# A change to a kernel

A Trainium2 kernel in raw Bass. Each change is traced through the code before it is run; then its result is given, and at the end why.

## The inputs

From the reference program:

~~~python
D_MODEL = 2048
BATCH = 1
SEQ = 256
DEPTH = 2
HEAD_DIM = 64
BLOCK = 128
WINDOW = 128
A_HEADS = D_MODEL // HEAD_DIM
A_KV_HEADS = 4
A_GROUP = A_HEADS // A_KV_HEADS
A_Q_DIM = A_HEADS * HEAD_DIM
A_KV_DIM = A_KV_HEADS * HEAD_DIM
B_HEADS = D_MODEL // HEAD_DIM
B_DIM = B_HEADS * HEAD_DIM
REL_BUCKETS = 32
REL_MAX_DIST = 128
D_FF = 5632
CONV_WIDTH = 3
LN_EPS = 1e-5
ALPHA = (2 * DEPTH) ** 0.25
BETA = (8 * DEPTH) ** -0.25
SCALE = HEAD_DIM ** -0.5
N_A_LAYERS = (DEPTH + 1) // 2
N_B_LAYERS = DEPTH // 2
kernel_name = 'hybrid_swa_sink_fox_convffn_deepnorm'
_drawn_inputs = setup_inputs
def setup_inputs(seed: int = 0) -> dict:
    key = jax.random.key(seed)
    ks = jax.random.split(key, 20)
    nrm = jax.random.normal
    f32 = jnp.float32
    x = nrm(ks[0], (BATCH, SEQ, D_MODEL), f32)
    din = D_MODEL ** -0.5
    a_w_qkv = jnp.concatenate([
        nrm(ks[1], (N_A_LAYERS, D_MODEL, A_Q_DIM), f32) * din,
        nrm(ks[2], (N_A_LAYERS, D_MODEL, A_KV_DIM), f32) * din,
        nrm(ks[3], (N_A_LAYERS, D_MODEL, A_KV_DIM), f32) * (din * BETA)], axis=-1)
    a_w_o = nrm(ks[4], (N_A_LAYERS, A_Q_DIM, D_MODEL), f32) * (A_Q_DIM ** -0.5 * BETA)
    a_sinks = nrm(ks[5], (N_A_LAYERS, A_HEADS), f32) * 0.5
    rel_bias = nrm(ks[6], (REL_BUCKETS, A_HEADS), f32) * 0.5
    b_w_qkvf = jnp.concatenate([
        nrm(ks[7], (N_B_LAYERS, D_MODEL, B_DIM), f32) * din,
        nrm(ks[8], (N_B_LAYERS, D_MODEL, B_DIM), f32) * din,
        nrm(ks[9], (N_B_LAYERS, D_MODEL, B_DIM), f32) * (din * BETA),
        nrm(ks[10], (N_B_LAYERS, D_MODEL, B_HEADS), f32) * (din * 0.5)], axis=-1)
    b_f_bias = 3.0 + 0.5 * nrm(ks[11], (N_B_LAYERS, B_HEADS), f32)
    b_w_o = nrm(ks[12], (N_B_LAYERS, B_DIM, D_MODEL), f32) * (B_DIM ** -0.5 * BETA)
    ffn_w_up = nrm(ks[13], (DEPTH, D_MODEL, 2 * D_FF), f32) * (din * BETA)
    ffn_conv_w = nrm(ks[14], (DEPTH, CONV_WIDTH, 2 * D_FF), f32) * (CONV_WIDTH ** -0.5)
    ffn_conv_b = nrm(ks[15], (DEPTH, 2 * D_FF), f32) * 0.02
    ffn_w_down = nrm(ks[16], (DEPTH, D_FF, D_MODEL), f32) * (D_FF ** -0.5 * BETA)
    ln_g = 1.0 + 0.02 * nrm(ks[17], (DEPTH, 2, D_MODEL), f32)
    ln_b = 0.02 * nrm(ks[18], (DEPTH, 2, D_MODEL), f32)
    return {'x': x, 'a_w_qkv': a_w_qkv, 'a_w_o': a_w_o, 'a_sinks': a_sinks, 'rel_bias': rel_bias,
            'b_w_qkvf': b_w_qkvf, 'b_f_bias': b_f_bias, 'b_w_o': b_w_o,
            'ffn_w_up': ffn_w_up, 'ffn_conv_w': ffn_conv_w, 'ffn_conv_b': ffn_conv_b,
            'ffn_w_down': ffn_w_down, 'ln_g': ln_g, 'ln_b': ln_b}
def setup_inputs(seed=0):
    import zlib
    import numpy as np
    out = dict(_drawn_inputs(seed))
    spreads = {}
    factors = {'a_sinks': 30.76, 'rel_bias': 3.714, 'b_f_bias': 34.2, 'ffn_conv_b': 8.0}
    for name, (base, spread) in spreads.items():
        noise = np.random.default_rng([zlib.crc32(name.encode()), seed]).standard_normal(out[name].shape)
        drawn = base * np.exp(spread * noise) if base else spread * noise
        out[name] = __import__('jax').numpy.asarray(drawn.astype(out[name].dtype))
    for name, factor in factors.items():
        out[name] = (out[name] * factor).astype(out[name].dtype)
    return out
~~~

## The kernel

This version passes the check below. Parts that the changes do not touch are left out, as marked.

~~~python
import math
from contextlib import ExitStack
import concourse.bass as bass
from concourse import mybir
FP32 = mybir.dt.float32
F32R = mybir.dt.float32r
ALU = mybir.AluOpType
ACT = mybir.ActivationFunctionType
P = 128
D = 2048
SEQ = 256
MT = SEQ // P
DEPTH = 2
HD = 64
HEADS = D // HD
KV_HEADS = 4
BUCKETS = 32
MAX_DIST = 128
D_FF = 5632
COLS = 512
KT = D // P
FT = D_FF // P
HG = 8
GROUPS = HEADS // HG
UP_PAIRS = D_FF // COLS
# ... lines 26 to 31 stand in the diff
GP_COLS = slice(3 * COLS, D)
MASKED = -3.0e38
SPAN = 3 * P
FIRST_STEP = 3
STEPS = HG + 3
KC = KT // 2
FC = FT // 2
CH_A_KV = 0
CH_A_Q = CH_A_KV + KC
CH_O = [CH_A_Q + GROUPS * KC]
CH_UP = [CH_O[0] + OUT_GROUPS * KC]
CH_DOWN = [CH_UP[0] + 2 * UP_PAIRS * KC]
CH_B = CH_DOWN[0] + OUT_GROUPS * FC
CH_O.append(CH_B + 3 * GROUPS * KC)
CH_UP.append(CH_O[1] + OUT_GROUPS * KC)
CH_DOWN.append(CH_UP[1] + 2 * UP_PAIRS * KC)
CH_END = CH_DOWN[1] + OUT_GROUPS * FC
# ... lines 49 to 51 left out
TURN_O = [(TURN_A_QT + GROUPS, TURN_A_Q + GROUPS)]
# ... lines 53 to 55 left out
TURN_O.append((TURN_B[0] + 3 * GROUPS, TURN_B[1] + 2 * GROUPS))
# ... lines 57 to 59 left out
TT_UP = [TT_A + 1 + GROUPS]
TT_B = TT_UP[0] + 2 * UP_PAIRS
TT_UP.append(TT_B + 2 * GROUPS)
LATE = KT - KT // GROUPS
OUT_DONE = 2 * KT - KT // GROUPS
# ... lines 65 to 72 left out
        self.eng, self.sem, self.base, self.n = eng, sem, 0, 0
# ... lines 74 to 83 left out
def trunk(nc, x, a_w_qkv, a_w_o, a_sinks, rel_bias, b_w_qkvf, b_f_bias, b_w_o,
          ffn_w_up, ffn_conv_w, ffn_conv_b, ffn_w_down, ln_g, ln_b, out):
    ctx = ExitStack()
    with ctx:
        def sb(name, shape, dt=FP32, where=ctx):
            return where.enter_context(nc.sbuf_tensor(name, shape, dt))
        def sem(name):
            return ctx.enter_context(nc.semaphore(name))
        res = sb("res", [P, MT, D])
        raw = sb("raw", [P, RING, 2, COLS])
        w_hi = sb("w_hi", [P, RING, 2, COLS], F32R)
        w_lo = sb("w_lo", [P, RING, 2, COLS], F32R)
        tok = sb("tok", [P, MT, COLS])
        cg = sb("cg", [P, 4, SEQ])
        cu = sb("cu", [P, 4, SEQ])
        lnp = sb("lnp", [P, 2, COLS])
        ident = sb("ident", [P, P])
        lncol = sb("lncol", [P, 2, DEPTH, 2, KT])
        convcol = sb("convcol", [P, DEPTH, 4, 2 * FT])
        cw = sb("cw", [P, 2, 4, 4])
        stats = sb("stats", [P, MT, OUT_GROUPS, 6])
# ... lines 105 to 108 left out
        mark = sb("mark", [P, HG])
        nmr = sb("nmr", [P, MT])
        with ExitStack() as first:
            xh = sb("xh", [P, KT, SEQ], F32R, first)
# ... lines 113 to 116 left out
        with ExitStack() as mix:
            oh = sb("oh", [P, KT, SEQ], F32R, mix)
            ol = sb("ol", [P, KT, SEQ], F32R, mix)
            bias = sb("bias", [P, HG, SPAN], FP32, mix)
            qT = sb("qT", [P, 4, SEQ], FP32, mix)
            kT = sb("kT", [P, 4, SEQ], FP32, mix)
            vv = sb("vv", [P, MT, COLS], FP32, mix)
            kTall = sb("kTall", [P, KV_HEADS, SEQ], FP32, mix)
            vall = sb("vall", [P, MT, KV_HEADS * HD], FP32, mix)
            prob = sb("prob", [P, 4, SPAN], FP32, mix)
            probT = sb("probT", [P, 2, SPAN], FP32, mix)
            onorm = sb("onorm", [P, MT, 4 * HD], FP32, mix)
            nmax = sb("nmax", [P, MT, HG], FP32, mix)
# ... lines 130 to 133 left out
            sinks = sb("sinks", [P, 2, HEADS], FP32, mix)
            sinkc = sb("sinkc", [P, 2, HG], FP32, mix)
            relT = sb("relT", [BUCKETS, HEADS], FP32, mix)
            reld = sb("reld", [HEADS, SPAN], FP32, mix)
            wf = sb("wf", [P, KT, HEADS], FP32, mix)
            wf_hi = sb("wf_hi", [P, KT, HEADS], F32R, mix)
            wf_lo = sb("wf_lo", [P, KT, HEADS], F32R, mix)
            fbc = sb("fbc", [HEADS, 1], FP32, mix)
            fs = [sb(f"fs{i}", [HEADS, SEQ], FP32, mix) for i in range(9)]
            cumq = sb("cumq", [P, MT, HEADS], FP32, mix)
        hid_h = sb("hid_h", [P, FT, SEQ], F32R)
        hid_l = sb("hid_l", [P, FT, SEQ], F32R)
        ps = ctx.enter_context(nc.psum_tensor("ps", [P, 8, COLS], FP32))
        S_BANK, O_BANK, PT_BANK, X_BANK = 4, 6, 7, 4
        rel_dram = nc.dram_tensor("rel_by_distance", (HEADS, P, SPAN), FP32).ap()
        cum_dram = nc.dram_tensor("minus_cumulated_decay", (HEADS, SEQ), FP32).ap()
# ... lines 150 to 154 left out
        chunks_used = sem("chunks_used")
        acc_free = [sem("acc_free0"), sem("acc_free1")]
        tok_turned = sem("tok_turned")
        ident_ready = sem("ident_ready")
        par_turned = sem("par_turned")
        par_ready = sem("par_ready")
        xt_turned = sem("xt_turned")
        xt_full = sem("xt_full")
        xt_high = sem("xt_high")
        xt_low = sem("xt_low")
        cols_free = sem("cols_free")
        scores_ready = sem("scores_ready")
        scores_used = sem("scores_used")
        probs_ready = sem("probs_ready")
        probsT_turned = sem("probsT_turned")
        probsT_ready = sem("probsT_ready")
        pv_done = sem("pv_done")
        o_ready = sem("o_ready")
# ... lines 173 to 178 stand in the diff
        silu_done = sem("silu_done")
        prod_ready = sem("prod_ready")
        hid_high = sem("hid_high")
        hid_low = sem("hid_low")
        cw_ready = sem("cw_ready")
        var_ready = sem("var_ready")
        sd_ready = sem("sd_ready")
        norm_ready = sem("norm_ready")
        z0_ready = sem("z0_ready")
        z1_ready = sem("z1_ready")
        res_ready = sem("res_ready")
        wf_in = sem("wf_in")
        wf_high = sem("wf_high")
        wf_low = sem("wf_low")
        fz_done = sem("fz_done")
# ... lines 194 to 200 left out
        fin_ready = sem("fin_ready")
        fin_gp = sem("fin_gp")
        full_in = sem("full_in")
        out_done = sem("out_done")
        gp_in = sem("gp_in")
        dve_own = sem("dve_own")
        act_own = sem("act_own")
        gp_own = sem("gp_own")
        block = ctx.enter_context(nc.Block())
        def k_tiles(w):
            return w.rearrange("(k p) n -> p k n", p=P)
        def bank(s, m):
            return ps[:, 2 * s + m, :]
        @block.sync
        def _(sp):
# ... lines 216 to 221 stand in the diff
                sp.dma_start(raw[:, loc % RING], w[:, 2 * c:2 * c + 2, bass.ds(col, COLS)]).then_inc(raw_in[loc % RING], 16)
            def load_group(w, col, b4, loc0, chunks):
                for c in range(chunks):
                    load_chunk(w, col, b4, loc0 + c, c)
            wa = k_tiles(a_w_qkv[0])
            wb = k_tiles(b_w_qkvf[0])
            for c in range(KC):
# ... lines 229 to 235 stand in the diff
                    with sp.Fori(0, GROUPS) as n:
                        for part in range(3):
                            load_group(wb, n * COLS + part * D, n * (3 * KC // 4) + CH_B // 4, part * KC, KC)
                wo = k_tiles((a_w_o if l == 0 else b_w_o)[0])
                for loc, (i, k) in enumerate(WOVEN_OUT[::2]):
                    load_chunk(wo, i * COLS, CH_O[l] // 4, loc, k // 2)
                for i in range(2, OUT_GROUPS):
                    load_group(wo, i * COLS, CH_O[l] // 4, i * KC, KC)
                wu = k_tiles(ffn_w_up[l])
                with sp.Fori(0, UP_PAIRS) as n:
                    for i in range(2):
                        load_group(wu, n * COLS + i * D_FF, n * (2 * KC // 4) + CH_UP[l] // 4, i * KC, KC)
                wd = k_tiles(ffn_w_down[l])
                with sp.Fori(0, OUT_GROUPS // 2) as n:
                    for i in range(2):
                        load_group(wd, n * (2 * COLS) + i * COLS, n * (2 * FC // 4) + CH_DOWN[l] // 4, i * FC, FC)
            ov = out[0].rearrange("(m p) d -> p m d", p=P)
            for i in (0, 1, 3, 2):
                if i < 3:
                    sp.wait_ge(fin_ready, 2 * i + 2)
                else:
                    sp.wait_ge(fin_gp, 2)
                sp.dma_start(ov[:, :, i * COLS:(i + 1) * COLS], res[:, :, i * COLS:(i + 1) * COLS]).then_inc(out_done, 16)
            sp.wait_ge(out_done, 64)
        @block.gpsimd
        def _(gp):
            own = Links(gp, gp_own)
            own.link(gp.memset(ident[:, :], 0.0))
            gp.affine_select(out=ident[:, :], in_=ident[:, :], compare_op=ALU.not_equal, fill=1.0, base=0,
                             pattern=[[-1, P]], channel_multiplier=1).then_inc(ident_ready, 1)
            gp.dma_start(sinks[:, 0, :], a_sinks[0:1, :].to_broadcast([P, HEADS])).then_inc(gp_in, 16)
            gp.dma_start(relT[:, :], rel_bias.rearrange("b h -> h b"), allow_slow_non_contiguous=True).then_inc(gp_in, 16)
            own.link(gp.memset(reld[:, :], MASKED))
            gp.wait_ge(gp_in, 32)
            own.link(gp.tensor_scalar(sinks[:, 1, :], sinks[:, 0, :], -1.0, None, ALU.mult))
            for b in range(BUCKETS):
                ds_ = [d for d in range(P) if bucket(d) == b]
# ... lines 273 to 283 stand in the diff
                    gp.dma_start(bias[:, :, lo:hi], bass.AP(rel_dram.tensor, off + at, [[SPAN - 1, P], [P * SPAN, HG], [1, hi - lo]])).then_inc(gp_in, 16)
                gp.wait_ge(probs_ready, n * HG)
                gp.tensor_copy(sinkc[:, :, :], sinks[:, :, bass.ds(n * HG, HG)])
                gp.wait_ge(acc_free[0], 2 * (TURN_A_KV + 2))
                gp.wait_ge(scores_ready, n * HG)
# ... lines 289 to 299 stand in the diff
                    cols = slice(i * COLS, (i + 1) * COLS)
                    gp.dma_start(lnp[:, 0, :], row_g[:, cols].to_broadcast([P, COLS])).then_inc(gp_in, 16)
                    gp.dma_start(lnp[:, 1, :], row_b[:, cols].to_broadcast([P, COLS])).then_inc(gp_in, 16)
                    loads += 32
                    gp.wait_ge(gp_in, loads)
                    gp.wait_ge(xt_turned, KC * (count + 1) + 2 * (i + 1))
                    for m in range(MT):
                        last = gp.tensor_tensor(res[:, m, cols], res[:, m, cols], lnp[:, 0, :], ALU.mult)
                    own.link(last)
                    for m in range(MT):
                        last = gp.tensor_tensor(res[:, m, cols], res[:, m, cols], lnp[:, 1, :], ALU.add)
                    last.then_inc(res_ready, 1)
                    gp.wait_ge(res_ready, 4 * count + i + 1)
                return loads
            def conv_weights(l):
                with gp.Fori(0, UP_PAIRS) as n:
# ... lines 316 to 318 left out
            gp_loads = scale_residual(0, 0, 0, gp_loads)
            gp.wait_ge(par_ready, 5)
            conv_weights(0)
            gp.wait_ge(chunks_used, CH_B)
            gp.dma_start(wf[:, :, :], k_tiles(b_w_qkvf[0])[:, :, 3 * D:3 * D + HEADS]).then_inc(wf_in, 16)
            gp.dma_start(fbc[:, :], b_f_bias.rearrange("a h -> h a"), allow_slow_non_contiguous=True).then_inc(wf_in, 16)
            gp_loads = scale_residual(0, 1, 1, gp_loads)
            gp.wait_ge(cum_ready, 1)
            gp.dma_start(cum_dram, fs[8][:, :]).then_inc(gp_in, 16)
            gp_loads += 16
            gp.wait_ge(gp_in, gp_loads)
            gp.wait_ge(cumq_ready, 1)
            with gp.Fori(0, GROUPS) as n:
                own.enter(n, 2)
                gp.wait_ge(scores_used, n * HG + GROUPS * HG)
                off = n * (HG * SEQ)
                gp.dma_start(bias[:, :, P:SPAN], bass.AP(cum_dram.tensor, off, [[0, P], [SEQ, HG], [1, 2 * P]])).then_inc(gp_in, 16)
                gp.dma_start(bias[:, :, 0:P], bass.AP(cum_dram.tensor, off, [[0, P], [SEQ, HG], [1, P]])).then_inc(gp_in, 16)
                gp.wait_ge(gp_in, n * 32 + (gp_loads + 32))
                def add_query(a, m):
                    return gp.tensor_tensor(bias[:, :, a:a + P], bias[:, :, a:a + P],
                                            cumq[:, m, bass.ds(n * HG, HG)].unsqueeze(2).to_broadcast([P, HG, P]), ALU.add)
                add_query(P, 1)
                for a in (0, 2 * P):
                    last = gp.affine_select(out=bias[:, :, a:a + P], in_=bias[:, :, a:a + P], compare_op=ALU.is_ge,
                                            fill=MASKED, base=0, pattern=[[0, HG], [-1, P]], channel_multiplier=1)
# ... lines 345 to 347 left out
                gp.sem_inc(bias_ready, 1)
                own.leave(GROUPS)
            gp_loads += 32 * GROUPS
            gp_loads = scale_residual(1, 0, 2, gp_loads)
            conv_weights(1)
            gp.wait_ge(chunks_used, CH_DOWN[1])
            for i, src in enumerate((ln_g, ln_b)):
                gp.dma_start(lnfull[:, i, :], src[1, 1:2, :].to_broadcast([P, D])).then_inc(full_in, 16)
            gp.wait_ge(full_in, 32)
            for m in range(MT):
                gp.wait_ge(z0_ready, 3 * KC + m + 1)
                own.link(gp.tensor_tensor(res[:, m, GP_COLS], res[:, m, GP_COLS], lnfull[:, 0, GP_COLS], ALU.mult))
                gp.tensor_tensor(res[:, m, GP_COLS], res[:, m, GP_COLS], lnfull[:, 1, GP_COLS], ALU.add).then_inc(fin_gp, 1)
        @block.scalar
        def _(act):
            def split(b4, loc):
                if isinstance(b4, int) and 4 * b4 + loc >= CH_END:
                    return
                act.wait_ge(raw_in[loc % RING], b4 * 16 + 16 * (loc // RING + 1))
                if not (isinstance(b4, int) and 4 * b4 + loc < RING):
                    act.wait_ge(chunks_used, b4 * 4 + (loc - RING + 1))
# ... lines 369 to 376 stand in the diff
                    split(b4, loc0)
                    loc0, count = loc0 + 1, count - 1
                if count >= 8:
                    with act.Fori(0, count // 4) as i:
                        for c in range(4):
                            split(i + (b4 + loc0 // 4), c)
                    loc0, count = loc0 + count // 4 * 4, count % 4
                for c in range(count):
                    split(b4, loc0 + c)
            def xt_evacuate(xi, l, s, g):
                if xi == 0:
                    act.wait_ge(xt_turned, g + 1)
                    src = ps[:, X_BANK + g % 4, :].rearrange("p (a t) -> p a t", a=2)
                else:
                    act.wait_ge(xt_full, KC * (xi - 1) + g + 1)
                    src = cg[:, 2 * (g % 2):2 * (g % 2) + 2, :]
                act.activation(xh[:, 2 * g:2 * g + 2, :], src, ACT.Copy).then_inc(xt_high, 1)
            def tok_copy(s, used, batch, scale=1.0):
                act.wait_ge(tok_turned, batch)
                act.wait_ge(chunks_used, used)
# ... lines 397 to 400 left out
            def attend(s, hc, sink):
                if s < HG:
# ... lines 403 to 409 left out
                    act.activation(prob[:, b, P:SPAN], prob[:, b, P:SPAN], ACT.Exp, scale=-1.0, bias=nmax[:, 1, s:s + 1],
# ... lines 411 to 422 left out
            def layer_norm(xi):
                act.wait_ge(var_ready, xi)
                act.activation(sd[:, :], var[:, :], ACT.Sqrt).then_inc(sd_ready, 1)
            def normalise(i):
                cols = slice(i * 2 * P, (i + 1) * 2 * P)
                act.activation(res[:, 0, cols], res[:, 0, cols], ACT.Identity, scale=rstd[:, 2, 0:1],
                               bias=nmr[:, 0:1]).then_inc(z0_ready, 1)
            def norm_and_first(xi, l, s):
                layer_norm(xi)
                act.wait_ge(norm_ready, xi)
                for i in range(3):
                    normalise(i)
                xt_evacuate(xi, l, s, 0)
                for i in range(3, 6):
                    normalise(i)
                xt_evacuate(xi, l, s, 1)
                for i in range(6, KC):
                    normalise(i)
            def mixer_a():
# ... lines 442 to 445 left out
                for k in slots(CH_A_Q // 4, 0):
                    if k == 0:
                        act.wait_ge(chunks_used, CH_A_Q)
# ... lines 449 to 456 left out
                def turn(n, b4, nk=KT):
                    tok_copy(1, n * KC + CH_A_Q, n + TT_A, SCALE)
                    for k in slots(b4, 0, nk):
                        if k == 2:
                            turned_copy(qT, 0, n + TT_A)
                        attention_slot(k, (n - 1) * HG, (n - 1) * 2, (n - 1) * 4, True)
                with act.Fori(0, GROUPS - 1) as i:
                    turn(i + 1, i * (KC // 4) + (CH_A_Q + KC) // 4)
                turn(GROUPS, CH_O[0] // 4, 2 * KT)
            def mixer_b():
                def turn(n, b4, first=False, nk=KT):
                    if not first:
                        act.wait_ge(pv_done, n * HG + (GROUPS - 1) * HG)
                        act.wait_ge(chunks_used, n * (3 * KC) + CH_B)
                        act.activation(vv[:, 0, :], bank(0, 0), ACT.Copy).then_inc(acc_free[0], 1)
                    for k in slots(b4, 0, nk):
                        if first:
# ... lines 474 to 479 left out
                        attention_slot(k, (n + (GROUPS - 1)) * HG, (n + (GROUPS - 1)) * 2, (n - 1) * 4, False)
                    if nk > KT:
                        return
                    tok_copy(0, n * (3 * KC) + (CH_B + KC), n * 2 + TT_B, SCALE)
                    for k in slots(b4, KC):
                        if k == 2:
                            turned_copy(qT, 0, n * 2 + TT_B)
                        if first and k == 7:
                            act.wait_ge(decay_abs, 1)
                            act.activation(fs[2][:, :], fs[1][:, :], ACT.Exp).then_inc(decay_exp, 1)
                        if first and k == 9:
# ... lines 491 to 496 left out
                turn(0, CH_B // 4, first=True)
                with act.Fori(0, GROUPS - 1) as i:
                    turn(i + 1, i * (3 * KC // 4) + (CH_B + 3 * KC) // 4)
                turn(GROUPS, CH_O[1] // 4, nk=2 * KT)
# ... lines 501 to 516 left out
            def mlp(l):
                def turn(n, b4, first=False):
                    if not first:
                        up_copy(l, n - 1)
                    for k in slots(b4, 0):
                        if first:
# ... lines 523 to 533 left out
                turn(0, CH_UP[l] // 4, first=True)
                with act.Fori(0, UP_PAIRS - 1) as i:
# ... lines 536 to 540 left out
                split_run(b4, KC + AHEAD, OUT_GROUPS * FC - KC - (AHEAD if l == DEPTH - 1 else 0))
# ... lines 542 to 545 left out
            for l in range(DEPTH):
# ... lines 547 to 551 left out
            split(0, 0)
            xt_evacuate(0, 0, 0, 1)
            for c in range(1, AHEAD):
                split(0, c)
            mixer_a()
            for l in range(DEPTH):
                if l == 1:
                    mixer_b()
                split_run(CH_O[l] // 4, 2 * KC + AHEAD, (OUT_GROUPS - 2) * KC)
# ... lines 561 to 564 left out
            layer_norm(4)
            act.wait_ge(norm_ready, 4)
            for m in range(MT):
                act.activation(res[:, m, GP_COLS], res[:, m, GP_COLS], ACT.Identity, scale=rstd[:, 2, m:m + 1],
                               bias=nmr[:, m:m + 1]).then_inc(z0_ready, 1)
        @block.vector
        def _(dve):
            own = Links(dve, dve_own)
            def split(b4, loc):
                if isinstance(b4, int) and 4 * b4 + loc >= CH_END:
                    return
                dve.wait_ge(high_ready, b4 * 4 + (loc + 1))
                if not (isinstance(b4, int) and 4 * b4 + loc < RING):
                    dve.wait_ge(chunks_used, b4 * 4 + (loc - RING + 1))
                s = loc % RING
# ... lines 580 to 588 stand in the diff
                    loc0, count = loc0 + 1, count - 1
                if count >= 8:
                    with dve.Fori(0, count // 4) as i:
                        for c in range(4):
                            split(i + (b4 + loc0 // 4), c)
                    loc0, count = loc0 + count // 4 * 4, count % 4
                for c in range(count):
                    split(b4, loc0 + c)
            def xt_evacuate(xi, l, s, g):
                if xi == 0:
                    src = ps[:, X_BANK + g % 4, :].rearrange("p (a t) -> p a t", a=2)
                else:
                    src = cg[:, 2 * (g % 2):2 * (g % 2) + 2, :]
                high = xh[:, 2 * g:2 * g + 2, :].bitcast(FP32)
                dve.wait_ge(xt_high, KC * xi + g + 1)
                dve.tensor_tensor(xl[:, 2 * g:2 * g + 2, :], src, high, ALU.subtract).then_inc(xt_low, 1)
            def xt_full_tiles(xi, l, s, g):
                dve.wait_ge(xt_turned, KC * xi + g + 1)
                if g >= 2:
                    dve.wait_ge(xt_low, KC * xi + g - 1)
# ... lines 609 to 613 left out
            def xt_next(xi, l, s, k):
                if k % 2 == 0 and k // 2 + 2 < KC:
                    if k == 0:
                        xt_full_tiles(xi, l, s, 2)
                    xt_evacuate(xi, l, s, k // 2 + 2)
                    if k // 2 + 3 < KC:
                        xt_full_tiles(xi, l, s, k // 2 + 3)
            def tok_copy(s, used, batch, scale=None):
                dve.wait_ge(tok_turned, batch)
                dve.wait_ge(chunks_used, used)
# ... lines 624 to 630 left out
            def attend(s, hc, group, sink):
                if s < HG:
# ... lines 633 to 640 left out
                    for m, (lo, hi) in enumerate(((0, P), (P, SPAN))):
# ... lines 642 to 646 left out
                if 0 <= j < HG:
# ... lines 648 to 650 left out
                    dve.tensor_copy(probT[:, j % 2, :], ps[:, PT_BANK, 0:SPAN]).then_inc(probsT_ready, 1)
            def out_norm(q, hc, quads, sink):
# ... lines 653 to 660 left out
                dve.tensor_tensor(onorm[:, :, :].rearrange("p m (j d) -> p (m j) d", d=HD),
                                  ps[:, O_BANK, :].rearrange("p (g d) -> p g d", d=HD),
                                  rden[:, q, :].unsqueeze(2).to_broadcast([P, MT * 4, HD]), ALU.mult).then_inc(o_ready, 1)
# ... lines 664 to 679 left out
            def residual(s, turn, used, n, pieces):
                dve.wait_ge(chunks_used, used)
                if pieces:
                    dve.wait_ge(res_ready, pieces)
                cols = bass.ds(n * COLS, COLS)
# ... lines 685 to 695 left out
            def out_projection(l):
                for n in range(2, OUT_GROUPS):
# ... lines 698 to 700 left out
                return out_residual(l, OUT_GROUPS - 1)
            def layer_norm(xi, last):
# ... lines 703 to 707 left out
                dve.wait_ge(sd_ready, xi)
# ... lines 709 to 713 left out
                dve.wait_ge(norm_ready, xi)
            def normalise(i):
                cols = slice(i * 2 * P, (i + 1) * 2 * P)
                dve.tensor_scalar(res[:, 1, cols], res[:, 1, cols], rstd[:, 2, 1:2], nmr[:, 1:2], ALU.mult, ALU.add)\
                   .then_inc(z1_ready, 1)
            def norm_and_first(xi, l, s, last):
                layer_norm(xi, last)
                for i in range(2):
                    normalise(i)
                xt_full_tiles(xi, l, s, 0)
                normalise(2)
                normalise(3)
                xt_evacuate(xi, l, s, 0)
                xt_full_tiles(xi, l, s, 1)
                normalise(4)
                normalise(5)
                xt_evacuate(xi, l, s, 1)
                normalise(6)
                normalise(7)
            def mixer_a():
                for k in slots(CH_A_KV // 4, 0):
                    if k % 2 == 0 and k // 2 + 2 < KC:
                        xt_evacuate(0, 0, 0, k // 2 + 2)
                    if k == 7:
                        dve.wait_ge(par_turned, 1)
                        dve.tensor_copy(lncol[:, :, :, :, :].rearrange("p a l s k -> p (a l s k)"), ps[:, 2, 0:P]).then_inc(par_ready, 1)
                        for l in range(DEPTH):
                            dve.wait_ge(par_turned, l + 2)
                            dve.tensor_copy(convcol[:, l].rearrange("p w t -> p (w t)"), ps[:, 2 + (1 + l) % 2, 0:8 * FT]).then_inc(par_ready, 2)
                for k in slots(CH_A_Q // 4, 0):
                    if k == 0:
                        dve.wait_ge(chunks_used, CH_A_Q)
# ... lines 746 to 753 left out
                def turn(n, b4, nk=KT):
                    tok_copy(1, n * KC + CH_A_Q, n + TT_A, SCALE)
                    for k in slots(b4, 0, nk):
                        if k == 2:
                            turned_copy(qT, 0, n + TT_A)
                        attention_slot(k, (n - 1) * HG, (n - 1) * 2, (n - 1) * 4, n - 1, True)
                        if k == OUT_DONE:
                            out_residual(0, 0)
                with dve.Fori(0, GROUPS - 1) as i:
                    own.enter(i, 4)
                    turn(i + 1, i * (KC // 4) + (CH_A_Q + KC) // 4)
                    own.leave(GROUPS - 1)
                turn(GROUPS, CH_O[0] // 4, 2 * KT)
            def decay(k):
                z, nabs, e, u, lnu, d, zero, cum, ncum = fs
                if k == 3:
                    dve.wait_ge(fz_done, 1)
                    dve.wait_ge(wf_in, 32)
                    own.link(dve.tensor_scalar(z[:, :], ps[0:HEADS, 6, 0:SEQ], fbc[:, 0:1], None, ALU.add))
# ... lines 773 to 790 left out
                if k == 13:
                    dve.wait_ge(cum_turned, 1)
                    dve.tensor_copy(cumq[:, :, :], ps[:, 7, 0:MT * HEADS].rearrange("p (m h) -> p m h", m=MT)).then_inc(cumq_ready, 1)
            def mixer_b():
                def turn(n, b4, first=False, nk=KT):
                    if not first:
                        dve.wait_ge(pv_done, n * HG + (GROUPS - 1) * HG)
                        dve.wait_ge(chunks_used, n * (3 * KC) + CH_B)
                        dve.tensor_copy(vv[:, 1, :], bank(0, 1)).then_inc(acc_free[0], 1)
                    for k in slots(b4, 0, nk):
                        if first:
# ... lines 802 to 806 left out
                        attention_slot(k, (n + (GROUPS - 1)) * HG, (n + (GROUPS - 1)) * 2, (n - 1) * 4, n + (GROUPS - 1), False)
                        if k == OUT_DONE:
                            out_residual(1, 0)
                    if nk > KT:
                        return
                    tok_copy(0, n * (3 * KC) + (CH_B + KC), n * 2 + TT_B, SCALE)
                    for k in slots(b4, KC):
                        if k == 2:
                            turned_copy(qT, 0, n * 2 + TT_B)
                        if first:
# ... lines 817 to 821 left out
                turn(0, CH_B // 4, first=True)
                with dve.Fori(0, GROUPS - 1) as i:
                    own.enter(i, 2)
                    turn(i + 1, i * (3 * KC // 4) + (CH_B + 3 * KC) // 4)
                    own.leave(GROUPS - 1)
                turn(GROUPS, CH_O[1] // 4, nk=2 * KT)
# ... lines 828 to 852 left out
            def mlp(l):
                def turn(n, b4, first=False):
                    if not first:
                        up_copy(l, n - 1)
                    for k in slots(b4, 0):
                        if first:
                            xt_next(1 + 2 * l, l, 0, k)
                        else:
                            up_finish(k, l, n - 1)
                    tok_copy(0, n * (2 * KC) + (CH_UP[l] + KC), n * 2 + TT_UP[l])
                    for k in slots(b4, KC):
                        if k in (5, 7):
                            conv(cg, 0, l, n, k - 5)
                turn(0, CH_UP[l] // 4, first=True)
                with dve.Fori(0, UP_PAIRS - 1) as i:
                    own.enter(i, 4)
                    turn(i + 1, i * (2 * KC // 4) + (CH_UP[l] + 2 * KC) // 4)
                    own.leave(UP_PAIRS - 1)
                b4, (t0, t1) = CH_DOWN[l] // 4, TURN_DOWN[l]
                pieces = 4 if l == 0 else 12
# ... lines 873 to 888 stand in the diff
                if l == 1:
                    mixer_b()
                norm_and_first(1 + 2 * l, l, 0, out_projection(l))
                last = mlp(l)
                if l == 0:
                    norm_and_first(2, 0, 1, last)
            layer_norm(4, last)
            dve.wait_ge(full_in, 32)
            for i in range(3):
                cols = slice(i * COLS, (i + 1) * COLS)
                for m in range(MT):
                    last = dve.scalar_tensor_tensor(res[:, m, cols], res[:, m, cols], mv[:, m, 0:1], lnfull[:, 0, cols],
                                                    ALU.subtract, ALU.mult)
                own.link(last)
                for m in range(MT):
# ... lines 904 to 906 left out
        def _(pe):
            def product(s, k, nk, lh, ll, slot):
                for m in range(MT):
                    rows = slice(m * P, (m + 1) * P)
# ... lines 911 to 913 left out
                    last = pe.matmul(o, lh[:, k, rows], w_hi[:, slot, k % 2, :], start=False, stop=(k == nk - 1))
                return last
            def group(s, turn, b4, loc0, lh=xh, ll=xl, nk=KT, before=None):
                pe.wait_ge(acc_free[s], 2 * turn)
                for k in range(nk):
                    loc = loc0 + k // 2
# ... lines 920 to 923 left out
                    last = product(s, k, nk, lh, ll, loc % RING)
                    if k % 2 == 1:
                        last.then_inc(chunks_used, 1)
                    yield k
            def xt_turn(xi, g):
                if xi == 0:
                    pe.wait_ge(res_in[g // 2], 16)
                else:
                    pe.wait_ge(z0_ready, KC * (xi - 1) + g + 1)
                    pe.wait_ge(z1_ready, KC * (xi - 1) + g + 1)
                for a in range(2):
                    k = 2 * g + a
                    for m in range(MT):
                        last = pe.transpose(ps[:, X_BANK + g % 4, a * SEQ + m * P:a * SEQ + (m + 1) * P],
                                            res[:, m, k * P:(k + 1) * P], ident[:, :])
                last.then_inc(xt_turned, 1)
# ... lines 940 to 951 stand in the diff
                for j in range(4):
                    for m in range(MT):
                        last = pe.transpose(ps[:, 2 * s + j // 2, (j % 2) * SEQ + m * P:(j % 2) * SEQ + (m + 1) * P],
                                            tok[:, m, j * P:(j + 1) * P], ident[:, :])
                last.then_inc(tok_turned, 1)
            def attend(s, hc, quads, shared, first_waits, value_waits):
                if s < HG:
                    if s == 0:
                        first_waits()
                    if s >= 2:
                        pe.wait_ge(scores_used, hc + (s - 1))
                    if s == 0:
                        pe.wait_ge(oT_low, quads)
                    rows = slice(HD * (s % 2), HD * (s % 2) + HD)
                    kt = 0 if shared else s // 2
                    o = ps[:, S_BANK + s % 2, :]
                    pe.matmul(o[:, 0:P], qT[rows, s // 2, 0:P], kT[rows, kt, 0:P], start=True, stop=True)
                    pe.matmul(o[:, P:SPAN], qT[rows, s // 2, P:SEQ], kT[rows, kt, :], start=True, stop=True).then_inc(scores_ready, 1)
                j = s - 2
                if 0 <= j < HG:
# ... lines 972 to 978 left out
                if 0 <= j < HG:
# ... lines 980 to 984 left out
                    cols = slice(0, HD) if shared else slice(j * HD, (j + 1) * HD)
# ... lines 986 to 989 left out
                    pe.matmul(o[1], pt[:, 2 * P:SPAN], vv[:, 1, cols], start=False, stop=True).then_inc(pv_done, 1)
# ... lines 991 to 997 left out
            def attention_slot(k, hc, quads, shared, first_waits, value_waits):
                if FIRST_STEP <= k < FIRST_STEP + STEPS:
                    attend(k - FIRST_STEP, hc, quads, shared, first_waits, value_waits)
                if k == 11:
                    pe.wait_ge(scores_used, hc + HG)
# ... lines 1003 to 1005 left out
            def out_pair(l):
                for slot, (i, k) in enumerate(WOVEN_OUT):
                    s = (i + 1) % 2
                    if k == 0:
                        pe.wait_ge(acc_free[s], 2 * TURN_O[l][s])
                    if slot == 0:
                        pe.wait_ge(oT_low, 2 * GROUPS * l + 2 * (GROUPS - 1))
                    if i == 0 and k in (LATE, LATE + 2):
                        pe.wait_ge(oT_low, 2 * GROUPS * l + 2 * (GROUPS - 1) + (k - LATE) // 2 + 1)
                    if slot % 2 == 0:
                        pe.wait_ge(low_ready, CH_O[l] + slot // 2 + 1)
                    last = product(s, k, KT, oh, ol, (slot // 2) % RING)
                    if slot % 2 == 1:
                        last.then_inc(chunks_used, 1)
# ... lines 1020 to 1025 stand in the diff
                        pe.transpose(ps[:, 2, 0:P], cu[:, 0, 0:P], ident[:, :]).then_inc(par_turned, 1)
                        for l in range(DEPTH):
                            if l == 1:
                                pe.wait_ge(par_ready, 1)
                            for w in range(4):
                                last = pe.transpose(ps[:, 2 + (1 + l) % 2, w * 2 * FT:(w + 1) * 2 * FT],
                                                    rows[0:2 * FT, 4 * l + w, :], ident[0:2 * FT, 0:2 * FT])
                            last.then_inc(par_turned, 1)
                pe.wait_ge(par_ready, 5)
                for k in group(1, TURN_A_Q, CH_A_Q // 4, 0):
                    if k == 1:
                        turn_tok(0, TURN_A_KV + 1, 0, 2 * (TURN_A_KV + 1))
                def woven(k, n):
                    if k == 1:
                        turn_tok(0, n - 1 + TURN_A_QT, 1, 2 * (n + TURN_A_Q))
                    def first_waits():
                        pe.wait_ge(acc_free[0], 2 * (n + TURN_A_QT))
                        pe.wait_ge(kv_ready, 2 * n - 1)
                    attention_slot(k, (n - 1) * HG, (n - 1) * 2, True, first_waits, lambda: pe.wait_ge(kv_ready, 2 * n))
                with pe.Fori(0, GROUPS - 1) as i:
                    for k in group(1, i + (TURN_A_Q + 1), i * (KC // 4) + (CH_A_Q + KC) // 4, 0):
                        woven(k, i + 1)
                for k in out_pair(0):
                    woven(k, GROUPS)
            def mixer_b():
                t0, t1 = TURN_B
                def woven(k, n):
                    def first_waits():
                        pe.wait_ge(acc_free[1], 2 * (n * 2 + t1))
                        pe.wait_ge(acc_free[0], 2 * (n * 3 - 1 + t0))
                    attention_slot(k, (n + (GROUPS - 1)) * HG, (n + (GROUPS - 1)) * 2, False, first_waits,
# ... lines 1057 to 1063 stand in the diff
                        o = ps[0:HEADS, 6, 0:SEQ]
                        for k in range(KT):
                            pe.matmul(o, wf_lo[:, k, :], xh[:, k, :], start=(k == 0), stop=False)
                            pe.matmul(o, wf_hi[:, k, :], xl[:, k, :], start=False, stop=False)
                            last = pe.matmul(o, wf_hi[:, k, :], xh[:, k, :], start=False, stop=(k == KT - 1))
                        last.then_inc(fz_done, 1)
                    for k in group(1, n * 2 + t1, b4, KC):
                        if k == 1:
                            turn_tok(0, n * 3 + (t0 + 1), 0, 2 * (n * 3 + (t0 + 1)))
                        if first and k == 12:
                            pe.wait_ge(cum_ready, 1)
                            for m in range(MT):
                                last = pe.transpose(ps[:, 7, m * HEADS:(m + 1) * HEADS], fs[7][:, m * P:(m + 1) * P],
                                                    ident[0:HEADS, 0:HEADS])
                            last.then_inc(cum_turned, 1)
                    for k in group(0, n * 3 + (t0 + 2), b4, 2 * KC):
                        if k == 1:
                            turn_tok(1, n * 2 + (t1 + 1), 1, 2 * (n * 2 + (t1 + 1)))
                turn(0, CH_B // 4, first=True)
                with pe.Fori(0, GROUPS - 1) as i:
                    turn(i + 1, i * (3 * KC // 4) + (CH_B + 3 * KC) // 4)
                for k in out_pair(1):
                    woven(k, GROUPS)
            def out_projection(l):
                for i in range(2, OUT_GROUPS):
                    for k in group((i + 1) % 2, TURN_O[l][(i + 1) % 2] + 1, CH_O[l] // 4, i * KC, oh, ol):
                        pass
            def mlp(l):
# ... lines 1092 to 1098 stand in the diff
                            turn_tok(0, n * 2 + (t0 + 1), 0, 2 * (n * 2 + (t0 + 1)))
                turn(0, CH_UP[l] // 4, first=True)
                with pe.Fori(0, UP_PAIRS - 1) as i:
                    turn(i + 1, i * (2 * KC // 4) + (CH_UP[l] + 2 * KC) // 4)
                last_turn = t1 + 2 * UP_PAIRS - 1
                turn_tok(1, last_turn, 1, 2 * last_turn)
                with pe.Fori(0, OUT_GROUPS // 2) as n:
                    for i in range(2):
                        for k in group(i, n + TURN_DOWN[l][i], n * (2 * FC // 4) + CH_DOWN[l] // 4, i * FC, hid_h, hid_l, FT,
                                       before=lambda c: pe.wait_ge(hid_low, UP_PAIRS * (l + 1) - (1 if c < FC - 2 else 0))
                                       if c in (0, FC - 2) else None):
                            pass
            pe.wait_ge(ident_ready, 1)
            mixer_a()
            for l in range(DEPTH):
# ... lines 1114 to 1138 left out
~~~

## The check

Each version is built for the chip and then run in the instruction-level simulator with its race detector on. The run must end, and the outputs must be finite and agree with the reference within bounds. A version can fail by a data race, a semaphore race, a deadlock, NaN or inf, wrong values, a read of memory that it has not written, or a refusal by the build. The simulator fills memory that was never written with NaN and refuses most reads of bytes that still belong to an earlier tile.

## Change 1, to the kernel above

~~~diff
--- before.py
+++ after.py
@@ -26,6 +26,7 @@
 OUT_GROUPS = D // COLS
 RING = 4
 AHEAD = 3
+LOW_AHEAD = 2
 ALPHA = (2 * DEPTH) ** 0.25
 SCALE = HD ** -0.5
 LN_EPS = 1e-5
@@ -173,6 +174,8 @@
         oT_turned = sem("oT_turned")
         oT_high = sem("oT_high")
         oT_low = sem("oT_low")
+        rel_built = sem("rel_built")
+        rel_out = sem("rel_out")
         bias_ready = sem("bias_ready")
         kv_ready = sem("kv_ready")
         conv_started = sem("conv_started")
@@ -216,6 +219,13 @@
             def load_input(i):
                 sp.dma_start(res[:, :, i * COLS:(i + 1) * COLS],
                              x[0].rearrange("(m p) d -> p m d", p=P)[:, :, i * COLS:(i + 1) * COLS]).then_inc(res_in[i], 16)
+            def repeat_bias(n):
+                if n == 0:
+                    sp.wait_ge(rel_built, 1)
+                else:
+                    sp.wait_ge(rel_out, 16 * n)
+                heads = slice(n * HG, (n + 1) * HG)
+                sp.dma_start(rel_dram[heads], reld[heads, :].unsqueeze(1).to_broadcast([HG, P, SPAN])).then_inc(rel_out, 16)
             def load_chunk(w, col, b4, loc, c):
                 if not (isinstance(b4, int) and 4 * b4 + loc < RING):
                     sp.wait_ge(low_ready, b4 * 4 + (loc - RING + 1))
@@ -229,7 +239,14 @@
                 if c < 4:
                     load_input(c)
                 load_chunk(wa, D, CH_A_KV // 4, c, c)
-            with sp.Fori(0, GROUPS) as n:
+                if c == 3:
+                    repeat_bias(0)
+                if c == 7:
+                    repeat_bias(1)
+            for n in range(2):
+                load_group(wa, n * COLS, n * (KC // 4) + CH_A_Q // 4, 0, KC)
+                repeat_bias(n + 2)
+            with sp.Fori(2, GROUPS) as n:
                 load_group(wa, n * COLS, n * (KC // 4) + CH_A_Q // 4, 0, KC)
             for l in range(DEPTH):
                 if l == 1:
@@ -273,11 +290,10 @@
                 lo, n = 2 * P - 1 - ds_[-1], len(ds_)
                 last = gp.tensor_copy(reld[:, lo:lo + n], relT[:, b:b + 1].to_broadcast([HEADS, n]))
             own.link(last)
-            gp.wait_ge(chunks_used, 1)
-            gp.dma_start(rel_dram, reld[:, :].unsqueeze(1).to_broadcast([HEADS, P, SPAN])).then_inc(gp_in, 16)
-            gp.wait_ge(gp_in, 48)
+            gp.sem_inc(rel_built, 1)
             with gp.Fori(0, GROUPS) as n:
                 own.enter(n, 0)
+                gp.wait_ge(rel_out, n * 16 + 16)
                 gp.wait_ge(scores_used, n * HG)
                 off = n * (HG * P * SPAN)
                 for lo, hi, at in ((P, SPAN, P - 1), (0, P, 2 * P - 1)):
@@ -289,11 +305,11 @@
                 gp.tensor_copy(kT[:, 0:1, :], kTall[:, bass.ds(n, 1), :]).then_inc(kv_ready, 1)
                 gp.wait_ge(pv_done, n * HG)
                 gp.tensor_copy(vv[:, :, 0:HD], vall[:, :, bass.ds(n * HD, HD)]).then_inc(kv_ready, 1)
-                gp.wait_ge(gp_in, n * 32 + 80)
+                gp.wait_ge(gp_in, n * 32 + 64)
                 gp.wait_ge(kv_ready, n * 2 + 2)
                 gp.sem_inc(bias_ready, 1)
                 own.leave(GROUPS)
-            gp_loads = 48 + 32 * GROUPS
+            gp_loads = 32 + 32 * GROUPS
             def scale_residual(l, s, count, loads):
                 row_g, row_b = ln_g[l, s:s + 1, :], ln_b[l, s:s + 1, :]
                 for i in range(4):
@@ -369,8 +385,10 @@
                 act.activation(w_hi[:, loc % RING], raw[:, loc % RING], ACT.Copy).then_inc(high_ready, 1)
             def slots(b4, loc0, nk=KT):
                 for k in range(nk):
+                    if k == nk - 2:
+                        split(b4, loc0 + k // 2 + AHEAD)
                     yield k
-                    if k % 2 == 0:
+                    if k % 2 == 0 and k != nk - 2:
                         split(b4, loc0 + k // 2 + AHEAD)
             def split_run(b4, loc0, count):
                 while loc0 % 4 and count:
@@ -580,9 +598,11 @@
                 dve.tensor_tensor(w_lo[:, s], raw[:, s], w_hi[:, s].bitcast(FP32), ALU.subtract).then_inc(low_ready, 1)
             def slots(b4, loc0, nk=KT):
                 for k in range(nk):
+                    if k == nk - 2:
+                        split(b4, loc0 + k // 2 + LOW_AHEAD)
                     yield k
-                    if k % 2 == 0:
-                        split(b4, loc0 + k // 2 + AHEAD)
+                    if k % 2 == 0 and k != nk - 2:
+                        split(b4, loc0 + k // 2 + LOW_AHEAD)
             def split_run(b4, loc0, count):
                 while loc0 % 4 and count:
                     split(b4, loc0)
@@ -873,16 +893,16 @@
                 up_copy(l, UP_PAIRS - 1)
                 for k in slots(b4, 0, KT):
                     up_finish(k, l, UP_PAIRS - 1)
-                split_run(b4, KC + AHEAD, FC - KC)
+                split_run(b4, KC + LOW_AHEAD, FC - KC)
                 for n in range(1, OUT_GROUPS):
                     residual((n - 1) % 2, (t0, t1)[(n - 1) % 2] + (n - 1) // 2, CH_DOWN[l] + n * FC, n - 1, pieces)
-                    split_run(b4, n * FC + AHEAD, FC - (AHEAD if l == DEPTH - 1 and n == OUT_GROUPS - 1 else 0))
+                    split_run(b4, n * FC + LOW_AHEAD, FC - (LOW_AHEAD if l == DEPTH - 1 and n == OUT_GROUPS - 1 else 0))
                 n = OUT_GROUPS
                 return residual((n - 1) % 2, (t0, t1)[(n - 1) % 2] + (n - 1) // 2, CH_DOWN[l] + n * FC, n - 1, pieces)
             xt_evacuate(0, 0, 0, 0)
             split(0, 0)
             xt_evacuate(0, 0, 0, 1)
-            for c in range(1, AHEAD):
+            for c in range(1, LOW_AHEAD):
                 split(0, c)
             mixer_a()
             for l in range(DEPTH):
@@ -940,12 +960,13 @@
             def x_ready(xi):
                 def before(c):
                     if c == 0:
-                        for g in range(4):
-                            xt_turn(xi, g)
-                    elif c + 3 < KC:
-                        xt_turn(xi, c + 3)
+                        xt_turn(xi, 0)
+                        xt_turn(xi, 1)
                     pe.wait_ge(xt_low, KC * xi + c + 1)
                 return before
+            def x_next(xi, k):
+                if k % 2 == 0 and k // 2 + 2 < KC:
+                    xt_turn(xi, k // 2 + 2)
             def turn_tok(s, turn, source_free, source_turns, n_tiles=4):
                 pe.wait_ge(acc_free[source_free], source_turns)
                 pe.wait_ge(acc_free[s], 2 * turn)
@@ -1020,6 +1041,7 @@
                     yield slot
             def mixer_a():
                 for k in group(0, TURN_A_KV, CH_A_KV // 4, 0, before=x_ready(0)):
+                    x_next(0, k)
                     if k == 5:
                         pe.wait_ge(par_in, 96)
                         rows = tok[:, :, :].rearrange("p m (a b) -> p (m a) b", b=P)
@@ -1057,7 +1079,9 @@
                                    lambda: pe.wait_ge(acc_free[0], 2 * (n * 3 + t0)))
                 def turn(n, b4, first=False):
                     for k in group(0, n * 3 + t0, b4, 0, before=x_ready(2) if first else None):
-                        if not first:
+                        if first:
+                            x_next(2, k)
+                        else:
                             woven(k, n)
                     if first:
                         pe.wait_ge(wf_low, 1)
@@ -1092,7 +1116,9 @@
                 t0, t1 = TURN_UP[l]
                 def turn(n, b4, first=False):
                     for k in group(0, n * 2 + t0, b4, 0, before=x_ready(1 + 2 * l) if first else None):
-                        if k == 2 and not first:
+                        if first:
+                            x_next(1 + 2 * l, k)
+                        elif k == 2:
                             turn_tok(1, n * 2 + (t1 - 1), 1, 2 * (n * 2 + (t1 - 1)))
                     for k in group(1, n * 2 + t1, b4, KC):
                         if k == 2:
~~~

### Trace

1. The diff, hunk by hunk.
 - `LOW_AHEAD = 2` is a new constant; `AHEAD = 3` stays.
 - New semaphores `rel_built` and `rel_out`.
 - `repeat_bias(n)` on sync: copies 8 partitions of `reld` to `rel_dram[heads]`, `rel_out` +16.
 - Sync stream: `repeat_bias(0)` at c=3, `repeat_bias(1)` at c=7, 2 and 3 after the first two A_Q groups; the loop becomes `sp.Fori(2, GROUPS)`.
 - gpsimd: loses its `rel_dram` DMA, the `chunks_used` wait and the `gp_in` 48 wait; gains `gp.sem_inc(rel_built, 1)` and a `rel_out` wait per trip; `gp_in` targets fall by 16.
 - scalar `slots`: the split of slot nk-2 moves ahead of the body.
 - vector `slots`: the same move, and lookahead 3 becomes 2; `split_run` calls and the start-up range follow.
 - tensor: `x_ready` turns only tiles 0 and 1 up front; the new `x_next` turns tile k//2+2 after slot k, called in three first groups. PSUM banks 4 to 7, `xt_turned`.

2. Bias path, data. HEADS = 32, HG = 8, GROUPS = 4, so `repeat_bias` writes heads 8n to 8n+7. Trip n on gpsimd reads from offset `n * HG*P*SPAN`. The largest offset inside one head is 255 + 127*383 + 127 = 49023, below 128*384 = 49152, so trip n reads only what DMA n wrote. `gp.wait_ge(rel_out, n * 16 + 16)` covers it.

3. Can two DMAs fill one `rel_out` count? The Trainium skill's DMA page warns that a shared semaphore can be satisfied by a later DMA's early completions. Here `sp.wait_ge(rel_out, 16 * n)` stands before DMA n, so only one is in flight and each 16 belongs to one DMA.

4. Who writes `reld` before sync reads it? The bucket copies on gpsimd, then `own.link(last)`, then `gp.sem_inc(rel_built, 1)`. The body of `link` is left out; the old DMA of `reld` rested on the same call. Nothing writes `reld` by that name later. Before that point gpsimd waits only for its own two loads (`gp_in` 32) and, in `own.link`, for its own earlier instructions, so sync's stop at c=3 ends.

5. `gp_in` arithmetic: 32 from the two loads, 32 per trip. Trip 0 waits 64, trip 3 waits 160, and `gp_loads` = 32 + 128 = 160. Consistent.

6. Sync order. `repeat_bias(2)` follows chunks 8 to 15, `repeat_bias(3)` follows chunks 16 to 23. Attention of the first head group is woven into the second A_Q group and needs only bias 0. No cycle appears.

7. Chunk coverage on vector. Start-up splits 0 and 1. Slots of the first group split 2 to 9, the next 10 to 17 and so on: contiguous. In the down projection, `slots` ends at KC+1 = 9, then `split_run(b4, 10, 14)` reaches 23, n=1 runs 24 to 45, n=2 46 to 67, n=3 68 to 89 (or 87 in the last layer). With l=0 the two extra chunks are B's 0 and 1. Contiguous. The body of vector's `out_projection` is left out, so its join is not checked.

8. Ring waits. Vector's split of slot k needs `chunks_used` for loc-3, chunk k/2-2, which PE frees at slot k-3. Scalar's early split at nk-2 needs chunk k/2-1, freed at k-1, before PE's body of k-1. Neither waits on its own later body.

9. PSUM reuse under `x_next`. Tile g overwrites the bank of tile g-4. It is issued after slot 2(g-2), whose `before` waited `xt_low` for tile g-2. Bank reuse is safe.

10. Tile availability to PE. `before(c)` waits `xt_low` KC*xi+c+1. Tiles 0 and 1 are turned at c=0, tile 2 after k=0, tile 7 after k=10. PE's own waits always name a tile already turned. Is every other wait during that first group also met, now that turning is later?

11. First group of `mixer_a`, by hand. Old `before`: c=0 turned 0 to 3, c=1 (k=2) turned 4, c=2 (k=4) turned 5. New: k=0 turns 2, k=2 turns 3, k=4 turns 4, k=6 turns 5. So on reaching k=5, old `xt_turned` is 6 and new `xt_turned` is 5.

12. At k=5 PE runs the parameter transposes. It issues `pe.transpose(ps[:, 2, 0:P], cu[:, 0, 0:P], ident[:, :]).then_inc(par_turned, 1)`, then l=0 into bank 3, then for l=1 `pe.wait_ge(par_ready, 1)`, because l=1 writes bank 2 again. PE stands inside slot 5 until `par_ready` reaches 1.

13. Who raises `par_ready`? Vector, under `if k == 7`: the `lncol` copy with `.then_inc(par_ready, 1)`, then +2 twice. The total of 5 matches PE's later `pe.wait_ge(par_ready, 5)` and gpsimd's, so no other increment is expected. Vector must therefore get through slot 6 first.

14. Vector slot 6: `if k % 2 == 0 and k // 2 + 2 < KC: xt_evacuate(0, 0, 0, k // 2 + 2)` gives g=5. That starts with `dve.wait_ge(xt_high, KC * xi + g + 1)`, so `xt_high` must be 6. Scalar's evacuation of g=5 starts with `act.wait_ge(xt_turned, g + 1)`, so `xt_turned` must be 6. The hidden scalar slot lines only decide when that call is made; the wait itself is printed.

15. The sixth `xt_turned` comes from `xt_turn(0, 5)`, which `x_next(0, 6)` issues after slot 6's product, behind the `par_ready` wait in PE's program. Cycle: PE slot 5 waits vector slot 7; vector slot 6 waits scalar's tile 5; scalar waits PE slot 6. Could vector skip ahead? `slots` is straight Python order on one queue, and VectorE is strict FIFO. Before the change tile 5 was turned at k=4, which is why this wait used to end.

16. Do the other first groups share it? There `xt_full_tiles` at slot k asks for tile k/2+3 while `x_next` gives k/2+2 after PE's slot k. Vector slot 0 asks for tile 2, then tile 3, and tile 3 comes after PE's slot 2, which needs low chunk 1 and `xt_low` 2, both earlier on vector. Slot k asks for the tile of PE slot k+2, needing low chunk k/2+1 from vector slot k-2. Those close.

17. Weighing. The bias path and chunk counts hold as far as printed. The stop in the first matmul group is independent of timing and comes before any output is stored. The forecast is a deadlock: tensor on `par_ready`, vector on `xt_high`, scalar on `xt_turned`.

Verdict before the run: it deadlocks (chance of passing: 3 in 100).

### Result

The version deadlocked.

~~~text
DeadlockException: Deadlock detected!
simulate(): machine quiescent with 15 timeline(s) still parked — deadlock:
  Core 0: ACT waits for PE, PE waits for DVE, DVE waits for ACT.
  The program has branches, so an instruction said to be still to come may never run.
  Core 0: ACT is stuck at I-1918 (Activation, kernel.py:411): xt_turned (Sem118) is 5 and must be >= 6. PE I-5817 (Matmult, kernel.py:957) would add 1, but comes 14 instructions after I-5801, where PE is stuck; 26 more instructions would add to it.
  Core 0: PE is stuck at I-5801 (Matmult, kernel.py:1053): par_ready (Sem117) is 0 and must be >= 1. DVE I-3431 (TensorCopy, kernel.py:759) would add 1, but comes 3 instructions after I-3426, where DVE is stuck; 2 more instructions would add to it.
  Core 0: DVE is stuck at I-3426 (TensorTensor, kernel.py:624): xt_high (Sem120) is 5 and must be >= 6. ACT I-1918 (Activation, kernel.
~~~

## Trying a fix

Steps 11 to 15 already found this fault. ACT lacks the sixth `xt_turned`, PE stops 14 instructions before it on `par_ready` 0, and DVE, waiting on `xt_high`, is 3 short of the `TensorCopy` that raises `par_ready`. The message is cut in its DVE entry. The parameter transposes must follow `x_next(0, 6)`.

~~~diff
--- before.py
+++ after.py
@@ -1043,5 +1043,5 @@
                 for k in group(0, TURN_A_KV, CH_A_KV // 4, 0, before=x_ready(0)):
                     x_next(0, k)
-                    if k == 5:
+                    if k == 7:
                         pe.wait_ge(par_in, 96)
                         rows = tok[:, :, :].rearrange("p m (a b) -> p (m a) b", b=P)
~~~

Tensor turns tile 5 after slot 6, so vector can pass slot 6 and meet the transposes at slot 7. Tensor's slot 7 needs only low chunk 3 and tile 3, both from vector slot 2. Banks 2 and 3 stay unused until the next group. The main risk is vector's left-out `out_projection`: if it still starts its splits at the old lookahead, chunk 18 is skipped and a later deadlock or misalignment shows. Chance of passing: 77 in 100.

The patched version passed the check.

The run confirms that the patched order ends with right outputs; it was not run on a chip, and it tested no hunk alone. The patch cures the fault and keeps the change, giving up the parameter block's place two slots earlier. "must follow `x_next(0, 6)`" is too strong: by the code, vector's `if k == 7:` made `if k == 5:` would also do. Slot 7 also waits `par_in` 96 and `par_ready` 1, not "only" chunk and tile.

## Why change 1 failed

The deciding rule comes from the code: a wait must not precede, on its own queue, the increment it indirectly needs. In the kernel before the change, `before(2)` had already turned tile 5 when tensor reached the wait. A chip would hang too (not run): the Trainium skill's page on hangs lists an unsatisfiable set of semaphore waits as a cause.

The trace in hindsight. The forecast was right. Step 11 decided it, by the count of tiles turned at slot 5, and steps 12 to 15 closed the loop; these hold. Steps 4 and 7 rested partly on left-out lines (`link`, vector's `out_projection`), and step 14 on the unseen place of scalar's call. The result settles step 14, since scalar is stuck on that very wait. The patched version, which differs in one line, ran to the end, so the bias path and chunk counts of steps 2 to 8 and the other first groups of step 16 met no failure in the simulator. The trace named no second fault, and none showed.

To carry over. When a change makes a producer on an in-order queue issue its work later, recount what it has signalled at each other wait on that queue. Then follow that wait through the other engines to see whether it needs a signal now issued behind it.
